# A change to a kernel

A Trainium2 kernel in raw Bass. Each change is traced through the code before it is run; then its result is given, and at the end why.

## The inputs

From the reference program:

~~~python
D_MODEL = 1024
BATCH = 1
SEQ = 512
DEPTH = 2
DEC_BATCH = 8
DEC_SEQ = 1
PAST_LEN = 2048
PAGE_SIZE = 128
EPS = 1e-6
N_SUB = 3
MACARON_W = 0.5
D_FF = 2816
HG_HEADS = 8
HG_KEY = 128
HG_VAL = 128
HG_WIDTH = HG_HEADS * HG_VAL
HG_CHUNK = 64
SSM_HEADS = 16
SSM_HEAD_DIM = 64
SSM_INNER = SSM_HEADS * SSM_HEAD_DIM
SSM_GROUPS = 4
SSM_STATE = 128
SSM_CONV = 4
SSM_CONV_CH = SSM_INNER + 2 * SSM_GROUPS * SSM_STATE
SSM_CHUNK = 64
AB_SIZES = (HG_HEADS * HG_KEY, HG_HEADS * HG_KEY, HG_WIDTH, HG_WIDTH, SSM_INNER, SSM_CONV_CH, SSM_HEADS)
AB_IN = sum(AB_SIZES)
AB_OUT = HG_WIDTH + SSM_INNER
MLA_HEADS = 16
MLA_Q_RANK = 512
MLA_KV_RANK = 256
MLA_NOPE = 128
MLA_ROPE = 64
MLA_V = 128
MLA_SCALE = (MLA_NOPE + MLA_ROPE) ** -0.5
ROPE_THETA = 10000.0
Q_BLOCK = 128
kernel_name = "hgrn2_ssd_mla_macaron_adaln_step"
F32 = jnp.float32
~~~

The reference program's inputs, by name, type and shape:

~~~text
x_prompt: float32 [1, 512, 1024]
x_sample: float32 [8, 1, 1024]
c_prompt: float32 [1, 1024]
c_sample: float32 [8, 1024]
state_hgrn: float32 [8, 8, 128, 128]
state_ssm: float32 [8, 16, 128, 64]
state_conv: float32 [8, 3, 2048]
cache_ckv: float32 [160, 128, 256]
cache_kpe: float32 [160, 128, 64]
page_table: int32 [8, 16]
ada_w: float32 [2, 1024, 9216]
ada_b: float32 [2, 9216]
norm_pre: float32 [2, 3, 1024]
norm_post: float32 [2, 3, 1024]
ffn_wg: float32 [2, 2, 1024, 2816]
ffn_wu: float32 [2, 2, 1024, 2816]
ffn_wd: float32 [2, 2, 2816, 1024]
w_in_ab: float32 [1024, 7184]
w_out_ab: float32 [2048, 1024]
hg_lb_logits: float32 [3, 1024]
hg_norm: float32 [1024]
ssm_conv_w: float32 [4, 2048]
ssm_conv_b: float32 [2048]
ssm_dt_bias: float32 [16]
ssm_a_log: float32 [16]
ssm_d: float32 [16]
ssm_norm: float32 [1024]
mla_w_dq: float32 [1024, 512]
mla_g_q: float32 [512]
mla_w_uq: float32 [512, 3072]
mla_w_dkv: float32 [1024, 320]
mla_g_kv: float32 [256]
mla_w_uk: float32 [256, 16, 128]
mla_w_uv: float32 [256, 16, 128]
mla_w_o: float32 [2048, 1024]
~~~

## The kernel

This version passes the check below. Parts that the changes do not touch are left out, as marked.

~~~python
from contextlib import ExitStack
import numpy as np
import concourse.bass as bass
from concourse import mybir
F32 = mybir.dt.float32
I32 = mybir.dt.int32
ALU = mybir.AluOpType
ACT = mybir.ActivationFunctionType
AX_X = mybir.AxisListType.X
P = 128
D = 1024
DC = D // P
NP_ = 512
NB = 8
T = NP_ + NB
HT = T // 2
FC = 2816 // P
NSEQ = 1 + NB
NMOD = 3 * DC
EPS = 1e-6
CH = 128
NCH = NP_ // CH
LEVELS = (64, 32, 16, 8, 4, 2, 1)
HG = 8
SG_ = 4
GH = 4
HD = 64
MH = 16
RC = 2
ROPE = 64
# ... lines 31 to 36 stand in the diff
_at = 0
# ... lines 38 to 42 left out
def constants():
# ... lines 44 to 59 left out
    half = ROPE // 2
# ... lines 61 to 68 left out
    own = np.full((16, NB, NB), NEG)
# ... lines 70 to 75 left out
    return t, masks
# ... lines 77 to 83 stand in the diff
            if sub != 1:
                LOADS["up", s] = n
# ... lines 86 to 102 left out
def build_program(nc, A, O):
    ctx = ExitStack()
    with ctx:
        def sb(name, shape, dt=F32):
            return ctx.enter_context(nc.sbuf_tensor(name, shape, dt))
        def sem(name):
            return ctx.enter_context(nc.semaphore(name))
        PS = ctx.enter_context(nc.psum_tensor("PS", [P, 8, 512], F32))
        CT = sb("consts", [P, N_CONST])
        MSK = sb("level_masks", [P, len(LEVELS), P], I32)
        X = sb("residual", [P, DC, T])
        H = sb("hidden", [P, DC, T])
        Y = sb("sub_out", [P, DC, T])
        R = sb("inv_rms", [P, T])
        MOD = sb("modulation", [P, NMOD, NSEQ])
        AM = sb("pre_scale", [P, DC, NSEQ])
        GM = sb("post_scale", [P, DC, NSEQ])
# ... lines 120 to 130 stand in the diff
        IDENT, ONES = const("ident"), const("ones")
        class Arena:
            def __init__(self, t, start=0):
                self.t, self.at = t, start
            def take(self, *shape, rows=P):
                n = int(np.prod(shape))
                ap = self.t[0:rows, self.at:self.at + n]
                self.at += n
                assert self.at <= self.t.shape[1], self.at
                if len(shape) == 1:
                    return ap
                names = "abcd"[:len(shape)]
                return ap.rearrange(f"p ({' '.join(names)}) -> p {' '.join(names)}",
                                    **{k: v for k, v in zip(names, shape)})
        ar = Arena(BIG)
        GU = ar.take(FC, T)
        SILU = ar.take(2, T)
        ar = Arena(BIG)
# ... lines 149 to 168 left out
        yar = Arena(Y[:].rearrange("p a b -> p (a b)"))
# ... lines 170 to 172 left out
        ar = Arena(BIG, mix0)
# ... lines 174 to 206 left out
        yar = Arena(Y[:].rearrange("p a b -> p (a b)"))
# ... lines 208 to 211 left out
        ar = Arena(BIG, mix0)
# ... lines 213 to 215 left out
        KPE = ar.take(T)
        QL = ar.take(RC, MH, NB)
        QPS = ar.take(MH, NB, rows=ROPE)
# ... lines 219 to 231 left out
        SNB = ar.take(2, 4)
# ... lines 233 to 254 stand in the diff
        sums_ready = sem("sums_ready")
# ... lines 256 to 259 left out
        gu_ready = sem("gu_ready")
        silu_ready = sem("silu_ready")
        gu_taken = sem("gu_taken")
        y_ready = sem("y_ready")
# ... lines 264 to 270 stand in the diff
        h_exp = sem("h_exp")
# ... lines 272 to 301 left out
        g_proj = sem("g_proj")
# ... lines 303 to 338 left out
        m_proj = sem("m_proj")
# ... lines 340 to 354 left out
        p_k = sem("p_k")
# ... lines 356 to 360 left out
        p_pt = sem("p_pt")
# ... lines 362 to 369 stand in the diff
        b_ex = sem("b_ex")
        b_pn = sem("b_pn")
        b_pt = sem("b_pt")
        b_ptc = sem("b_ptc")
        b_o = sem("b_o")
# ... lines 375 to 377 left out
        def fencer(eng):
            state = [0]
            def fence():
                state[0] += 1
                eng.drain().then_inc(stage_done, 1)
                eng.wait_ge(stage_done, 3 * state[0])
            return fence
        def pair(bank, cols=HT, rows=P):
# ... lines 386 to 388 left out
        def apart(eng):
            eng.sem_inc(wait_passed, 1)
        def w_ready(pe, base, i, jj):
            slot = (base + jj) % 2
            pe.wait_ge(w_arrived[slot], i * 16 + 16 * ((base + jj) // 2 + 1))
            return slot
        @block.sync
        def _(sp):
            sp.dma_start(CT[:, :], A["const"]).then_inc(const_in, 16)
            sp.dma_start(MSK[:, :, :], A["masks"]).then_inc(const_in, 16)
            sp.dma_start(X[:, :, :], A["x"]).then_inc(const_in, 16)
            sp.dma_start(CS[:, :, :], A["c"]).then_inc(const_in, 16)
            sp.dma_start(ADB[:, :, :], A["ada_b"]).then_inc(const_in, 16)
            sp.dma_start(NPRE[:, :, :], A["norm_pre"]).then_inc(const_in, 16)
            sp.dma_start(NPOST[:, :, :], A["norm_post"]).then_inc(const_in, 16)
            sp.dma_start(TABLE[:, :], A["page_table"]).then_inc(const_in, 16)
            def load(base, i, jj, tiles, src):
                slot = (base + jj) % 2
                sp.wait_ge(w_free, i * 2 + (base + jj + 1))
                sp.dma_start(W[:, slot, 0:tiles * P], src).then_inc(w_arrived[slot], 16)
# ... lines 409 to 413 left out
            def down(s, src, tiles, first):
                base = LOADS["down", s]
# ... lines 416 to 421 stand in the diff
                if layer == 0:
                    with sp.Fori(0, HG) as h:
# ... lines 424 to 429 left out
                else:
                    base = LOADS["latent"]
                    load(base, 0, 0, 16, A["mla_dq"][0])
                    load(base, 0, 1, 16, A["mla_dq"][1])
                    load(base, 0, 2, 24, A["mla_dkv"])
# ... lines 435 to 448 stand in the diff
                ffn_up(layer * 3 + 2, layer * 2 + 1)
                down(layer * 3 + 2, A["ffn_wd"], FC, (layer * 2 + 1) * DC)
        @block.gpsimd
# ... lines 452 to 465 stand in the diff
            with pool.Fori(0, HG) as h:
                pool.wait_ge(h_done, h + 1)
                apart(pool)
                pool.dma_start(S0, A["state_hgrn"][h]).then_inc(s_loaded, 16)
                pool.wait_ge(h_s, h + 1)
                apart(pool)
                pool.dma_start(O["hgrn_prompt"][h], ST[:, NCH - 1, :]).then_inc(out_stored, 16)
                pool.wait_ge(s_new, h + 1)
                apart(pool)
# ... lines 475 to 481 stand in the diff
                pool.wait_ge(g_done, g + 1)
                apart(pool)
                pool.dma_start(STC, A["state_conv"][g]).then_inc(st_in, 16)
                pool.dma_start(SM0, A["state_ssm"][g]).then_inc(st_in, 16)
# ... lines 486 to 495 left out
                apart(pool)
# ... lines 497 to 513 stand in the diff
        @block.tensor
        def _(pe):
            fence = fencer(pe)
            pe.sem_inc(w_free, 2)
# ... lines 518 to 524 left out
            def tiles(slot, first, n):
# ... lines 526 to 540 stand in the diff
                product(0, [ONES] * DC, rows_of(Y, DC)).then_inc(sums_ready, 1)
# ... lines 542 to 545 left out
            def ffn_up(s, n):
                base = LOADS["up", s]
                with pe.Fori(0, FC // 2) as i:
                    for jj in range(2):
                        slot = w_ready(pe, base, i, jj)
                        pe.wait_ge(gu_taken, i * 2 + (n * FC + jj + 1))
# ... lines 552 to 559 stand in the diff
                with pe.Fori(0, DC // 2) as i:
                    for jj in range(2):
# ... lines 562 to 569 stand in the diff
                with pe.Fori(0, HG) as h:
                    pe.wait_ge(h_done, h + 1)
# ... lines 572 to 579 stand in the diff
                    for c in range(NCH):
                        for k in range(DC):
                            pe.matmul(PS[:, 6, c * P:(c + 1) * P], H[:, k, c * CH:(c + 1) * CH], wi[k],
                                      start=(k == 0), stop=(k == DC - 1))
# ... lines 584 to 591 stand in the diff
                                         const("sel", NB)[:, b * P:(b + 1) * P], VS, start=True, stop=True)
# ... lines 593 to 597 left out
                    for n in range(1 + len(LEVELS)):
# ... lines 599 to 601 left out
                        for c in range(NCH):
                            cc = slice(c * CH, (c + 1) * CH)
# ... lines 604 to 615 left out
                    for c in range(NCH):
                        cc = slice(c * CH, (c + 1) * CH)
# ... lines 618 to 629 left out
            def ssm():
                fence()
                pe.wait_ge(g_in, 80)
                product(0, [DTW[:, k, :] for k in range(DC)], rows_of(H, DC), rows=16).then_inc(d_pe, 1)
# ... lines 634 to 637 left out
                pe.transpose(PS[0:NB, 3, 0:16], DT[:, NP_:T], IDENT[0:16, 0:16]).then_inc(d_pe, 1)
                fence()
                with pe.Fori(0, SG_) as g:
                    pe.wait_ge(g_done, g + 1)
# ... lines 642 to 656 stand in the diff
                        for x in range(2):
# ... lines 658 to 672 left out
                    for c in range(NCH):
                        cc = slice(c * CH, (c + 1) * CH)
# ... lines 675 to 688 left out
                    for j in range(GH):
                        lo = (j % 2) * HD
                        for c in range(NCH):
                            cc = slice(c * CH, (c + 1) * CH)
# ... lines 693 to 707 left out
            def mla():
                base = LOADS["latent"]
                for c in range(4):
# ... lines 711 to 724 stand in the diff
                product(0, [ONES] * 2, rows_of(QN, 2)).then_inc(m_ss, 1)
                product(2, [const("perm")], [QR]).then_inc(m_perm, 1)
# ... lines 727 to 731 left out
                def head_pair(i, jj):
                    n = i * 2 + jj
                    slot = w_ready(pe, LOADS["pairs"], i, jj)
                    pe.wait_ge(p_oc, n * 2 + 2)
                    for c in range(3):
                        product(2 * c, tiles(slot, 4 * ((c + 2) % 3), 4), rows_of(CQ, 4)).then_inc(p_q, 1)
                    pe.wait_ge(p_qc, n * 3 + 3)
                    product(0, [const("perm")], [QR]).then_inc(p_perm, 1)
# ... lines 740 to 753 left out
                    for hh in range(2):
                        for k in range(RC):
# ... lines 756 to 763 stand in the diff
                    pe.wait_ge(p_vc, n + 1)
# ... lines 765 to 772 left out
                    for hh in range(2):
# ... lines 774 to 780 left out
                        for kb in range(4):
# ... lines 782 to 819 stand in the diff
                    for k in range(RC):
                        last = pe.matmul(PS[:, 0, hh * NB:(hh + 1) * NB], W[:, slot, (k * 8 + hh) * P:(k * 8 + hh + 1) * P],
# ... lines 822 to 824 left out
                pe.sem_inc(w_free, 1)
                slot = w_ready(pe, LOADS["uv"], 0, 1)
# ... lines 827 to 832 left out
                pe.sem_inc(w_free, 1)
# ... lines 834 to 841 stand in the diff
                    ssm()
# ... lines 843 to 851 left out
        def _(act):
# ... lines 853 to 856 left out
            def pre_norm(s):
                for c in range(DC):
                    act.activation(Y[:, c, :], X[:, c, :], ACT.Square).then_inc(pre_sq, 1)
                root(2 * s + 1)
                for c in range(DC):
                    act.wait_ge(xr_ready, s * DC + c + 1)
                    act.activation(H[:, c, 0:NP_], H[:, c, 0:NP_], ACT.Identity, bias=MOD[:, c, 0:1],
                                   scale=AM[:, c, 0:1])
# ... lines 865 to 868 left out
            def ffn_up(n):
# ... lines 870 to 881 stand in the diff
            def hgrn():
                act.wait_ge(lb_exp, 1)
                act.activation(LB, LB, ACT.Exp).then_inc(lb_exp, 1)
                fence()
# ... lines 886 to 893 stand in the diff
                    act.activation(BB, FG[:, 0:NP_], ACT.Ln).then_inc(h_lf, 1)
                    act.wait_ge(h_d, h * 9 + 1)
                    act.activation(EB, BB, ACT.Exp).then_inc(h_ex, 1)
                    act.wait_ge(h_d, h * 9 + 2)
                    act.activation(KD, KD, ACT.Exp).then_inc(h_ex, 1)
                    for n in range(len(LEVELS)):
                        act.wait_ge(h_d, h * 9 + (3 + n))
                        act.activation(DL[:, n, :], DL[:, n, :], ACT.Exp).then_inc(h_ex, 1)
                    act.wait_ge(h_kt, h + 1)
                    act.activation(KDT.rearrange("p a b -> p (a b)"), PS[:, 4, :], ACT.Copy).then_inc(h_kdt, 1)
# ... lines 904 to 909 left out
                    act.activation(R[:, :], R[:, :], ACT.Exp, scale=-0.5).then_inc(h_r, 1)
                fence()
            def ssm():
# ... lines 913 to 915 left out
                act.activation(SMS[:, 2:3], SMS[:, 1:2], ACT.Exp).then_inc(d_act, 1)
# ... lines 917 to 923 left out
                with act.Fori(0, SG_) as g:
# ... lines 925 to 936 stand in the diff
                    act.wait_ge(g_xt, g + 1)
                    act.activation(EA.rearrange("p a b -> p (a b)"), PS[:, 7, 256:256 + GH * NB], ACT.Exp)
                    act.wait_ge(g_bc, g + 1)
                    for j in range(GH):
                        act.activation(CEX[:, j, :], PS[:, j, :], ACT.Exp).then_inc(g_bcx, 1)
                    act.wait_ge(g_wl, g + 1)
                    act.activation(WL.rearrange("p a b -> p (a b)"), WL.rearrange("p a b -> p (a b)"), ACT.Exp)
                    act.activation(EL.rearrange("p a b -> p (a b)"), EL.rearrange("p a b -> p (a b)"),
                                   ACT.Exp).then_inc(g_wle, 1)
                    for j in range(GH):
                        act.wait_ge(g_seg, g * 4 + (j + 1))
                        act.activation(SEG[:, j, :], SEG[:, j, :], ACT.Exp).then_inc(g_sege, 1)
# ... lines 949 to 955 left out
                    act.activation(R[:, :], R[:, :], ACT.Exp, scale=-0.5).then_inc(g_r, 1)
                fence()
# ... lines 958 to 963 stand in the diff
                    act.wait_ge(m_proj, 5 + c)
# ... lines 965 to 970 stand in the diff
                    act.activation(R[:, :], R[:, :], ACT.Sqrt).then_inc(m_root, 1)
# ... lines 972 to 974 left out
                with act.Fori(0, MH // 4) as i:
                    for jj in range(2):
                        n = i * 2 + jj
                        for c in range(3):
                            act.wait_ge(p_q, n * 3 + (c + 1))
                            dst = QR if c == 0 else QN[:, c - 1, :]
                            act.activation(two(dst), pair(2 * c), ACT.Copy).then_inc(p_qc, 1)
                        act.wait_ge(p_v, n + 1)
# ... lines 983 to 988 stand in the diff
                                nk = (qb + 1) * P
                                act.wait_ge(p_mx, n * 8 + (hh * 4 + qb + 1))
                                act.activation(PR[:, hh, qb, 0:nk], PS[:, 4 * hh + qb, 0:nk], ACT.Exp,
                                               bias=SNB[:, hh, qb:qb + 1], scale=SCALE,
                                               accum_out=SRS[:, hh, qb:qb + 1]).then_inc(p_pr, 1)
                        for hh in range(2):
# ... lines 995 to 997 left out
                            for kb in range(4):
                                last = act.activation(PTR[:, kb, 0:NP_ - kb * P], PS[:, 4 * hh + kb, 0:NP_ - kb * P],
                                                      ACT.Copy)
                            last.then_inc(p_ptc, 1)
# ... lines 1002 to 1017 stand in the diff
                    act.activation(OC[:, 8 * n:8 * n + 8, NP_:T],
                                   PS[:, n, 0:8 * NB].rearrange("p (a b) -> p a b", a=8), ACT.Copy)
                fence()
# ... lines 1021 to 1028 stand in the diff
                    ssm()
# ... lines 1030 to 1035 left out
        @block.vector
# ... lines 1037 to 1043 stand in the diff
            dve.sem_inc(h_done, 1)
            dve.sem_inc(h_ptk, 4)
            def bcast(ap, axis, n):
                ap = ap.unsqueeze(axis)
                shape = list(ap.shape)
# ... lines 1049 to 1059 stand in the diff
                ts(two(R[:, :]), pair(0), 1.0 / width, EPS, ALU.mult, ALU.add).then_inc(var_ready, 1)
# ... lines 1061 to 1313 left out
            def mla():
# ... lines 1315 to 1334 left out
                with dve.Fori(0, MH // 4) as i:
                    for jj in range(2):
# ... lines 1337 to 1356 left out
                        for hh in range(2):
                            for qb in range(4):
                                nk = (qb + 1) * P
                                dve.wait_ge(p_pr, n * 8 + (hh * 4 + qb + 1))
                                dve.reciprocal(SRI[:, hh, qb:qb + 1], SRS[:, hh, qb:qb + 1])
                                dve.drain()
                                ts(PR[:, hh, qb, 0:nk], PR[:, hh, qb, 0:nk], SRI[:, hh, qb:qb + 1], None, ALU.mult)\
                                    .then_inc(p_pn, 1)
# ... lines 1365 to 1388 stand in the diff
                fence()
                fence()
            def rotate(dst):
                bank = 2 if dst is KPE else 0
                tt(two(TMP), pair(bank), two(const("sin")), ALU.mult)
                tt(dst, QR, const("cos"), ALU.mult)
                dve.drain()
                return tt(dst, dst, TMP, ALU.add)
            dve.wait_ge(const_in, 128)
# ... lines 1398 to 1405 stand in the diff
                    ssm()
                elif s == 4:
# ... lines 1408 to 1414 stand in the diff
def _lay_out(v):
    cat = np.concatenate
    c = np.ascontiguousarray
    out = {}
    out["const"], out["masks"] = constants()
# ... lines 1420 to 1426 stand in the diff
    g, u = (v[n].reshape(4, DC, P, FC, P).transpose(0, 3, 2, 1, 4).reshape(4 * FC, P, DC * P)
# ... lines 1428 to 1435 left out
    cc = _tiled(w[:, 6656:7168], DC, SG_)
    out["w_hgrn"] = np.stack([cat([q, f], axis=2), cat([i, gate], axis=2)], axis=1).reshape(2 * HG, P, 2 * DC * P)
    out["w_ssm"] = np.stack([cat([xs[0::2], xs[1::2], b], axis=2), cat([cc, z[0::2], z[1::2]], axis=2)],
                            axis=1).reshape(2 * SG_, P, 3 * DC * P)
# ... lines 1440 to 1449 left out
        return cat([xs, bc], axis=2).transpose(1, 3, 2, 0)
# ... lines 1451 to 1468 left out
    out["mla_uv"] = v["mla_w_uv"].reshape(RC, P, 2, 8 * P).transpose(2, 1, 0, 3).reshape(2, P, 16 * P)
    out["mla_wo"] = _tiled(v["mla_w_o"], 16, DC).reshape(DC, P, 16 * P)
# ... lines 1471 to 1479 stand in the diff
_OUTS = {"y": (P, DC, T), "hgrn_prompt": (HG, P, P), "hgrn_sample": (HG, P, NB, P),
         "ssm_prompt": (SG_, P, GH, HD), "ssm_sample": (SG_, P, NB, GH, HD),
         "conv_prompt": (SG_, P, 4, 3), "conv_sample": (SG_, P, 4, 3, NB), "ckv": (P, RC, T), "kpe": (ROPE, T)}
def kernel(**inputs):
# ... lines 1484 to 1488 left out
    A = {n: nc.dram_tensor(f"in_{n}", a.shape, _mybir.dt.from_np(a.dtype), kind="ExternalInput").ap()
# ... lines 1490 to 1495 left out
    ckv = o["ckv"].transpose(2, 1, 0).reshape(T, RC * P)
    kpe = o["kpe"].T
    def rows(a):
# ... lines 1499 to 1508 left out
~~~

## The check

Each version is built for the chip and then run in the instruction-level simulator with its race detector on. The run must end, and the outputs must be finite and agree with the reference within bounds. A version can fail by a data race, a semaphore race, a deadlock, NaN or inf, wrong values, a read of memory that it has not written, or a refusal by the build. The simulator fills memory that was never written with NaN and refuses most reads of bytes that still belong to an earlier tile.

## Change 1, to the kernel above

~~~diff
--- before.py
+++ after.py
@@ -31,6 +31,7 @@
 PAGE = 128
 NPAGE = 16
 PAST = PAGE * NPAGE
+PAGE_W = 4 * PAGE + 64
 SCALE = float((128 + 64) ** -0.5)
 NEG = -1e30
 _COLS = {}
@@ -77,7 +78,8 @@
 WS = 24
 LOADS = {}
 def _plan():
-    n = 0
+    LOADS["mod"] = 0
+    n = NMOD // 3
     for layer in range(2):
         for sub in range(3):
             s = layer * 3 + sub
@@ -120,11 +122,11 @@
         CS = sb("silu_c", [P, DC, NSEQ])
         CE = sb("exp_c", [P, DC, NSEQ])
         W = sb("weight_ring", [P, 2, WS * P])
-        AD = sb("ada_ring", [P, 4, DC * P])
+        AD = sb("ada_chunks", [P, 3 * DC * P])
         ADB = sb("ada_bias", [P, 6, NMOD])
         NPRE = sb("norm_pre", [P, 6, DC])
         NPOST = sb("norm_post", [P, 6, DC])
-        BIG = sb("arena", [P, 22400])
+        BIG = sb("arena", [P, 23600])
         def const(name, rows=P):
             a0, a1 = _COLS[name]
             return CT[0:rows, a0:a1]
@@ -233,22 +235,24 @@
         SRS = ar.take(2, 4)
         SRI = ar.take(2, 4)
         ar = Arena(BIG, mla0)
-        KT = ar.take(RC, PAST)
-        KN_ = ar.take(NPAGE, RC * P)
         QLB = ar.take(RC, MH)
-        QPB = ar.take(MH, rows=ROPE)
+        QPB = ar.take(MH)
+        RDG = ar.take(MH, rows=MH)
         PTD = ar.take(NPAGE + 1, MH)
-        DST = ar.take(8, rows=MH)
+        DST = ar.take(12, rows=MH)
+        PD = ar.take(PAST + NB, rows=MH)
         har = Arena(H[:].rearrange("p a b -> p (a b)"))
-        KPT = har.take(PAST, rows=ROPE)
-        PD = har.take(PAST + NB, rows=MH)
+        yar = Arena(Y[:].rearrange("p a b -> p (a b)"))
+        PAGES = [[ar.take(PAGE_W) for _ in range(NPAGE)],
+                 [har.take(PAGE_W) for _ in range(7)] + [yar.take(PAGE_W) for _ in range(7)]
+                 + [ar.take(PAGE_W) for _ in range(2)]]
         TABLE = sb("page_table", [1, NB * NPAGE], I32)
         stage_done = sem("stage_done")
         const_in = sem("const_in")
         wait_passed = sem("wait_passed")
         w_arrived = [sem("w_arrived0"), sem("w_arrived1")]
         w_free = sem("w_free")
-        ada_arrived = [sem(f"ada_arrived{c}") for c in range(4)]
+        ada_arrived = sem("ada_arrived")
         mod_ready = sem("mod_ready")
         mod_taken = sem("mod_taken")
         pre_sq = sem("pre_sq")
@@ -264,7 +268,7 @@
         y_taken = sem("y_taken")
         out_stored = sem("out_stored")
         c_exp = sem("c_exp")
-        N_FENCES = 37
+        N_FENCES = 32
         vec_in = sem("vec_in")
         lb_exp = sem("lb_exp")
         h_proj = sem("h_proj")
@@ -362,8 +366,8 @@
         p_ptc = sem("p_ptc")
         p_o = sem("p_o")
         p_oc = sem("p_oc")
-        k_in = sem("k_in")
-        k_free = sem("k_free")
+        k_in = [sem("k_in0"), sem("k_in1")]
+        k_free = [sem("k_free0"), sem("k_free1")]
         b_q = sem("b_q")
         b_sc = sem("b_sc")
         b_mx = sem("b_mx")
@@ -416,6 +420,12 @@
                 with sp.Fori(0, DC // 2) as i:
                     for jj in range(2):
                         load(base, i, jj, tiles, src[i * 2 + (first + jj)])
+                        if s < 5:
+                            sp.wait_ge(mod_taken, i * 6 + ((s + 1) * NMOD + 3 * jj + 3))
+                            sp.dma_start(AD[:, :], A["ada_w"][i * 2 + ((s + 1) * 8 + jj)]).then_inc(ada_arrived, 16)
+            with sp.Fori(0, NMOD // 6) as i:
+                for jj in range(2):
+                    load(0, i, jj, 24, A["ada_w"][i * 2 + jj])
             for layer in range(2):
                 ffn_up(layer * 3, layer * 2)
                 down(layer * 3, A["ffn_wd"], FC, layer * 2 * DC)
@@ -435,14 +445,13 @@
                     with sp.Fori(0, MH // 4) as i:
                         for jj in range(2):
                             load(LOADS["pairs"], i, jj, 24, A["mla_pairs"][i * 2 + jj])
-                    with sp.Fori(0, NB) as b:
-                        sp.wait_ge(k_free, b + 1)
-                        for pg in range(NPAGE):
-                            page = sp.value_load(TABLE[0:1, bass.ds(b * NPAGE + pg, 1)], min_val=0,
-                                                 max_val=A["ckvT"].shape[0] - 1)
-                            sp.dma_start(KT[:, :, pg * PAGE:(pg + 1) * PAGE], A["ckvT"][page]).then_inc(k_in, 16)
-                            sp.dma_start(KN_[:, pg, :], A["ckv"][page]).then_inc(k_in, 16)
-                            sp.dma_start(KPT[:, pg * PAGE:(pg + 1) * PAGE], A["kpeT"][page]).then_inc(k_in, 16)
+                    with sp.Fori(0, NB // 2) as b:
+                        for bb in range(2):
+                            sp.wait_ge(k_free[bb], b + 1)
+                            for pg in range(NPAGE):
+                                page = sp.value_load(TABLE[0:1, bass.ds(b * (2 * NPAGE) + (bb * NPAGE + pg), 1)],
+                                                     min_val=0, max_val=A["pages"].shape[0] - 1)
+                                sp.dma_start(PAGES[bb][pg], A["pages"][page]).then_inc(k_in[bb], 16)
                     load(LOADS["uv"], 0, 0, 16, A["mla_uv"][0])
                     load(LOADS["uv"], 0, 1, 16, A["mla_uv"][1])
                     down(4, A["mla_wo"], 16, 0)
@@ -452,14 +461,6 @@
         def _(pool):
             pool.sem_inc(s_stored, 1)
             pool.sem_inc(st_ok, 1)
-            def ada(s):
-                with pool.Fori(0, NMOD // 4) as i:
-                    for c in range(4):
-                        pool.wait_ge(mod_taken, i * 4 + (s * NMOD + c + 1))
-                        apart(pool)
-                        pool.dma_start(AD[:, c, :], A["ada_w"][i * 4 + (s * NMOD + c)]).then_inc(ada_arrived[c], 16)
-            ada(0)
-            ada(1)
             pool.wait_ge(stage_done, 3 * 5)
             pool.dma_start(LB, A["lb_logits"]).then_inc(vec_in, 16)
             pool.dma_start(HVEC[:, 2, :], A["hg_norm"]).then_inc(vec_in, 16)
@@ -475,7 +476,7 @@
                 pool.dma_start(O["hgrn_sample"][h], S0).then_inc(out_stored, 16)
                 pool.wait_ge(out_stored, h * 32 + 32)
                 pool.sem_inc(s_stored, 1)
-            pool.wait_ge(stage_done, 3 * 9)
+            pool.wait_ge(stage_done, 3 * 8)
             for dst, name in ((CW, "conv_w"), (DSK, "ssm_d"), (SNW, "ssm_norm"), (DTW, "w_dt"), (SMS[:, 0:2], "ssm_small")):
                 pool.dma_start(dst, A[name]).then_inc(g_in, 16)
             with pool.Fori(0, SG_) as g:
@@ -497,17 +498,13 @@
                 pool.dma_start(O["ssm_sample"][g], SM0).then_inc(st_out, 16)
                 pool.wait_ge(st_out, g * 80 + 80)
                 pool.sem_inc(st_ok, 1)
-            ada(2)
-            ada(3)
-            pool.wait_ge(stage_done, 3 * 24)
+            pool.wait_ge(stage_done, 3 * 21)
             pool.dma_start(GQ, A["mla_gq"]).then_inc(m_cks, 16)
             pool.dma_start(GKV, A["mla_gkv"]).then_inc(m_cks, 16)
-            ada(4)
             pool.wait_ge(m_norm, 3)
             pool.dma_start(O["ckv"], CKV).then_inc(out_stored, 16)
             pool.dma_start(O["kpe"], KPE[0:ROPE, :]).then_inc(out_stored, 16)
             pool.wait_ge(out_stored, 32 * HG + 32)
-            ada(5)
             pool.wait_ge(stage_done, 3 * N_FENCES)
             pool.dma_start(O["y"], X[:, :, :]).then_inc(out_stored, 16)
             pool.wait_ge(out_stored, 32 * HG + 48)
@@ -526,15 +523,18 @@
                 return [W[:, slot, (first + k) * P:(first + k + 1) * P] for k in range(n)]
             def rows_of(buf, n):
                 return [buf[:, k, :] for k in range(n)]
-            def modulation(s):
-                with pe.Fori(0, NMOD // 4) as i:
-                    for c in range(4):
-                        pe.wait_ge(ada_arrived[c], i * 16 + (16 * 6 * s + 16))
-                        pe.wait_ge(mod_taken, i * 4 + (s * NMOD + c + 1))
-                        for k in range(DC):
-                            last = pe.matmul(PS[:, 4 + c, 0:NSEQ], AD[:, c, k * P:(k + 1) * P],
-                                             CS[:, k, :], start=(k == 0), stop=(k == DC - 1))
-                        last.then_inc(mod_ready, 1)
+            def mod_chunks(s, i, jj, tile):
+                for c in range(3):
+                    pe.wait_ge(mod_taken, i * 6 + (s * NMOD + 3 * jj + c + 1))
+                    for k in range(DC):
+                        last = pe.matmul(PS[:, 4 + c, 0:NSEQ], tile(c * DC + k), CS[:, k, :],
+                                         start=(k == 0), stop=(k == DC - 1))
+                    last.then_inc(mod_ready, 1)
+            def modulation():
+                with pe.Fori(0, NMOD // 6) as i:
+                    for jj in range(2):
+                        slot = w_ready(pe, LOADS["mod"], i, jj)
+                        mod_chunks(0, i, jj, lambda t: W[:, slot, t * P:(t + 1) * P])
                 fence()
             def pre_norm(s):
                 pe.wait_ge(pre_sq, DC * (s + 1))
@@ -552,8 +552,6 @@
                         product(4 * jj, tiles(slot, 0, DC), rows_of(H, DC))
                         last = product(4 * jj + 2, tiles(slot, DC, DC), rows_of(H, DC))
                         last.then_inc(gu_ready, 1)
-                        pe.wait_ge(gu_ready, i * 2 + (n * FC + jj + 1))
-                        pe.sem_inc(w_free, 1)
                 fence()
             def down(s, src, nk):
                 base = LOADS["down", s]
@@ -562,8 +560,9 @@
                         slot = w_ready(pe, base, i, jj)
                         pe.wait_ge(y_taken, i * 2 + (s * DC + jj + 1))
                         product(2 * jj, tiles(slot, 0, nk), rows_of(src, nk)).then_inc(y_ready, 1)
-                        pe.wait_ge(y_ready, i * 2 + (s * DC + jj + 1))
-                        pe.sem_inc(w_free, 1)
+                        if s < 5:
+                            pe.wait_ge(ada_arrived, i * 32 + (16 * (8 * s + jj + 1)))
+                            mod_chunks(s + 1, i, jj, lambda t: AD[:, t * P:(t + 1) * P])
                 fence()
             def hgrn():
                 fence()
@@ -572,8 +571,6 @@
                     slot = w_ready(pe, LOADS["hgrn"], h, 0)
                     product(0, tiles(slot, 0, DC), rows_of(H, DC)).then_inc(h_proj, 1)
                     product(2, tiles(slot, DC, DC), rows_of(H, DC)).then_inc(h_proj, 1)
-                    pe.wait_ge(h_proj, h * 4 + 2)
-                    pe.sem_inc(w_free, 1)
                     slot = w_ready(pe, LOADS["hgrn"], h, 1)
                     product(4, tiles(slot, DC, DC), rows_of(H, DC)).then_inc(h_proj, 1)
                     wi = tiles(slot, 0, DC)
@@ -584,8 +581,6 @@
                     for k in range(DC):
                         last = pe.matmul(PS[0:NB, 7, 0:P], H[:, k, NP_:T], wi[k], start=(k == 0), stop=(k == DC - 1))
                     last.then_inc(h_proj, 1)
-                    pe.wait_ge(h_proj, h * 4 + 4)
-                    pe.sem_inc(w_free, 1)
                     pe.wait_ge(h_v, h + 1)
                     for b in range(NB):
                         last = pe.matmul(PS[:, 6 + b // 4, (b % 4) * P:(b % 4 + 1) * P],
@@ -642,15 +637,11 @@
                     slot = w_ready(pe, LOADS["ssm"], g, 0)
                     for c in range(3):
                         product(2 * c, tiles(slot, c * DC, DC), rows_of(H, DC)).then_inc(g_proj, 1)
-                    pe.wait_ge(g_proj, g * 6 + 3)
-                    pe.sem_inc(w_free, 1)
                     slot = w_ready(pe, LOADS["ssm"], g, 1)
                     product(6, tiles(slot, 0, DC), rows_of(H, DC)).then_inc(g_proj, 1)
                     for c in range(2):
                         pe.wait_ge(g_raw, g * 4 + (c + 1))
                         product(2 * c, tiles(slot, (c + 1) * DC, DC), rows_of(H, DC)).then_inc(g_proj, 1)
-                    pe.wait_ge(g_proj, g * 6 + 6)
-                    pe.sem_inc(w_free, 1)
                     pe.wait_ge(g_x, g + 1)
                     pe.wait_ge(g_raw, g * 4 + 4)
                     for c in range(NCH):
@@ -711,14 +702,10 @@
                     if c % 2 == 0:
                         slot = w_ready(pe, base, 0, c // 2)
                     product(2 * c, tiles(slot, (c % 2) * DC, DC), rows_of(H, DC)).then_inc(m_proj, 1)
-                pe.wait_ge(m_proj, 4)
-                pe.sem_inc(w_free, 2)
                 slot = w_ready(pe, base, 0, 2)
                 for c in range(3):
                     pe.wait_ge(m_copy, c + 2)
                     product(2 * (c + 1), tiles(slot, c * DC, DC), rows_of(H, DC)).then_inc(m_proj, 1)
-                pe.wait_ge(m_proj, 7)
-                pe.sem_inc(w_free, 1)
                 product(0, [ONES] * 4, rows_of(Y[:, 4:8, :], 4)).then_inc(m_ss, 1)
                 pe.wait_ge(m_copy, 7)
                 pe.wait_ge(m_var, 1)
@@ -756,8 +743,6 @@
                             last = pe.matmul(PS[:, 4 + hh, :], uk[hh * 2 + k], CKV[:, k, 0:NP_],
                                              start=(k == 0), stop=(k == RC - 1))
                     last.then_inc(p_k, 1)
-                    pe.wait_ge(p_k, n + 1)
-                    pe.sem_inc(w_free, 1)
                     pe.wait_ge(p_kc, n + 1)
                     pe.wait_ge(p_qp, n + 1)
                     pe.wait_ge(p_qlt, n + 1)
@@ -782,38 +767,49 @@
                             last = pe.matmul(PS[:, 4 * hh, kb * P:NP_], VT[:, kb, hh, :], PTR[:, kb, 0:NP_ - kb * P],
                                              start=(kb == 0), stop=(kb == 3))
                         last.then_inc(p_o, 1)
-                with pe.Fori(0, MH // 4) as i:
-                    for jj in range(2):
-                        head_pair(i, jj)
-                fence()
-                pe.sem_inc(k_free, 1)
-                with pe.Fori(0, NB) as b:
+                def decode(b2, bb):
+                    b = b2 * 2 + bb
                     pe.wait_ge(b_q, b + 1)
-                    pe.wait_ge(k_in, b * (48 * NPAGE) + 48 * NPAGE)
+                    pe.wait_ge(k_in[bb], b2 * (16 * NPAGE) + 16 * NPAGE)
                     for kb in range(4):
-                        cc = slice(kb * 512, (kb + 1) * 512)
-                        for r in range(RC):
-                            pe.matmul(PS[0:MH, kb, :], QLB[:, r, :], KT[:, r, cc], start=(r == 0), stop=False)
-                        last = pe.matmul(PS[0:MH, kb, :], QPB, KPT[:, cc], start=False, stop=True)
+                        for pg in range(4 * kb, 4 * kb + 4):
+                            page = PAGES[bb][pg]
+                            out = PS[0:MH, kb, (pg % 4) * PAGE:(pg % 4 + 1) * PAGE]
+                            for r in range(RC):
+                                pe.matmul(out, QLB[:, r, :], page[:, r * PAGE:(r + 1) * PAGE],
+                                          start=(r == 0), stop=False)
+                            for half in range(2):
+                                rows = slice(half * ROPE, (half + 1) * ROPE)
+                                last = pe.matmul(out[:, half * 64:half * 64 + 64], QPB[rows, :],
+                                                 page[rows, 4 * PAGE:4 * PAGE + 64], start=False, stop=(half == 1))
+                        last.then_inc(b_sc, 1)
                     for r in range(RC):
                         pe.matmul(PS[0:MH, 4, 0:NB], QLB[:, r, :], CKV[:, r, NP_:T], start=(r == 0), stop=False)
-                    pe.matmul(PS[0:MH, 4, 0:NB], QPB, KPE[0:ROPE, NP_:T], start=False, stop=True).then_inc(b_sc, 1)
+                    pe.matmul(PS[0:MH, 4, 0:NB], QPB[0:ROPE, :], KPE[0:ROPE, NP_:T], start=False, stop=True)\
+                        .then_inc(b_sc, 1)
                     pe.wait_ge(b_pn, b + 1)
-                    apart(pe)
                     for pg in range(NPAGE):
-                        pe.transpose(PS[:, 5, pg * MH:(pg + 1) * MH], PD[:, pg * PAGE:(pg + 1) * PAGE],
-                                     IDENT[0:MH, 0:MH])
-                    pe.transpose(PS[0:NB, 6, 0:MH], PD[:, PAST:PAST + NB], IDENT[0:MH, 0:MH]).then_inc(b_pt, 1)
+                        pe.matmul(PS[:, 5, pg * MH:(pg + 1) * MH], PD[:, pg * PAGE:(pg + 1) * PAGE], RDG,
+                                  start=True, stop=True)
+                    pe.matmul(PS[0:NB, 6, 0:MH], PD[:, PAST:PAST + NB], RDG, start=True, stop=True).then_inc(b_pt, 1)
                     pe.wait_ge(b_ptc, b + 1)
                     for r in range(RC):
                         for pg in range(NPAGE):
-                            pe.matmul(PS[:, 7, r * MH:(r + 1) * MH], KN_[:, pg, r * P:(r + 1) * P], PTD[:, pg, :],
+                            pe.matmul(PS[:, 7, r * MH:(r + 1) * MH],
+                                      PAGES[bb][pg][:, (2 + r) * PAGE:(3 + r) * PAGE], PTD[:, pg, :],
                                       start=(pg == 0), stop=False)
                         last = pe.matmul(PS[:, 7, r * MH:(r + 1) * MH], CKVS[:, r, :], PTD[0:NB, NPAGE, :],
                                          start=False, stop=True)
                     last.then_inc(b_o, 1)
-                    pe.wait_ge(b_o, b + 1)
-                    pe.sem_inc(k_free, 1)
+                with pe.Fori(0, MH // 4) as i:
+                    for jj in range(2):
+                        head_pair(i, jj)
+                fence()
+                for bb in range(2):
+                    pe.sem_inc(k_free[bb], 1)
+                with pe.Fori(0, NB // 2) as b2:
+                    for bb in range(2):
+                        decode(b2, bb)
                 fence()
                 slot = w_ready(pe, LOADS["uv"], 0, 0)
                 for hh in range(8):
@@ -834,8 +830,8 @@
                 fence()
             pe.wait_ge(const_in, 128)
             pe.wait_ge(c_exp, 2)
+            modulation()
             for s in range(6):
-                modulation(s)
                 pre_norm(s)
                 if s == 1:
                     hgrn()
@@ -870,12 +866,14 @@
                 with act.Fori(0, FC // 2) as i:
                     for jj in range(2):
                         act.wait_ge(gu_ready, i * 2 + (n * FC + jj + 1))
+                        act.sem_inc(w_free, 1)
                         act.activation(two(SILU[:, jj, :]), pair(4 * jj), ACT.Silu).then_inc(silu_ready, 1)
                 fence()
             def down(s):
                 with act.Fori(0, DC // 2) as i:
                     for jj in range(2):
                         act.wait_ge(y_ready, i * 2 + (s * DC + jj + 1))
+                        act.sem_inc(w_free, 1)
                         act.activation(two(Y[:, i * 2 + jj, :]), pair(2 * jj), ACT.Copy)
                         act.activation(two(H[:, i * 2 + jj, :]), pair(2 * jj), ACT.Square).then_inc(y_taken, 1)
                 fence()
@@ -886,8 +884,11 @@
                 with act.Fori(0, HG) as h:
                     for n, dst in enumerate((E1, E2, E3)):
                         act.wait_ge(h_proj, h * 4 + (n + 1))
+                        if n == 1:
+                            act.sem_inc(w_free, 1)
                         act.activation(two(dst), pair(2 * n), ACT.Exp, scale=-1.0).then_inc(h_exp, 1)
                     act.wait_ge(h_proj, h * 4 + 4)
+                    act.sem_inc(w_free, 1)
                     act.activation(VV.rearrange("p a b -> p (a b)"), PS[:, 6, :], ACT.Copy)
                     act.activation(VS, PS[0:NB, 7, 0:P], ACT.Copy).then_inc(h_v, 1)
                     act.wait_ge(h_f, h + 1)
@@ -925,12 +926,16 @@
                     act.wait_ge(st_ok, g + 1)
                     for c in range(4):
                         act.wait_ge(g_proj, g * 6 + (c + 1))
+                        if c == 2:
+                            act.sem_inc(w_free, 1)
                         act.activation(two(XR[:, c, :]), pair(2 * c), ACT.Copy).then_inc(g_raw, 1)
                     act.wait_ge(g_conv, g + 1)
                     act.activation(EV.rearrange("p a b -> p (a b)"), CV.rearrange("p a b -> p (a b)"), ACT.Exp,
                                    scale=-1.0).then_inc(g_cexp, 1)
                     for z in range(2):
                         act.wait_ge(g_proj, g * 6 + (5 + z))
+                        if z == 1:
+                            act.sem_inc(w_free, 1)
                         act.activation(two(GZ[:, z, :]), pair(2 * z), ACT.Exp, scale=-1.0).then_inc(g_zexp, 1)
                     act.wait_ge(g_tr, g + 1)
                     act.activation(BTK.rearrange("p a b -> p (a b)"), PS[:, 6, :], ACT.Copy).then_inc(g_btk, 1)
@@ -958,6 +963,8 @@
             def mla():
                 for c in range(4):
                     act.wait_ge(m_proj, c + 1)
+                    if c % 2:
+                        act.sem_inc(w_free, 1)
                     act.activation(two(CQ[:, c, :]), pair(2 * c), ACT.Copy)
                     act.activation(two(Y[:, 4 + c, :]), pair(2 * c), ACT.Square).then_inc(m_copy, 1)
                 for c in range(RC):
@@ -965,6 +972,7 @@
                     act.activation(two(CKV[:, c, :]), pair(2 * c + 2), ACT.Copy)
                     act.activation(two(QN[:, c, :]), pair(2 * c + 2), ACT.Square).then_inc(m_copy, 1)
                 act.wait_ge(m_proj, 7)
+                act.sem_inc(w_free, 1)
                 act.activation(two(QR), pair(6), ACT.Copy).then_inc(m_copy, 1)
                 for n in range(2):
                     act.wait_ge(m_var, n + 1)
@@ -983,6 +991,7 @@
                         act.activation(VT.rearrange("p a b c -> p (a b c)").rearrange("p (a b) -> p a b", a=2),
                                        PS[:, 6:8, :], ACT.Copy).then_inc(p_vc, 1)
                         act.wait_ge(p_k, n + 1)
+                        act.sem_inc(w_free, 1)
                         act.activation(KN, PS[:, 4:6, :], ACT.Copy).then_inc(p_kc, 1)
                         for hh in range(2):
                             for qb in range(4):
@@ -1002,16 +1011,21 @@
                             act.wait_ge(p_o, n * 2 + (hh + 1))
                             act.activation(OC[:, n * 2 + hh, 0:NP_], PS[:, 4 * hh, :], ACT.Copy).then_inc(p_oc, 1)
                 fence()
-                with act.Fori(0, NB) as b:
-                    act.wait_ge(b_mx, b + 1)
-                    act.activation(PD[:, 0:PAST].rearrange("p (a b) -> p a b", a=4), PS[0:MH, 0:4, :], ACT.Exp,
-                                   bias=DST[:, 3:4], scale=SCALE, accum_out=DST[:, 4:5])
-                    act.activation(PD[:, PAST:PAST + NB], PS[0:MH, 4, 0:NB], ACT.Exp, bias=DST[:, 3:4], scale=SCALE,
-                                   accum_out=DST[:, 5:6])
-                    act.drain().then_inc(b_ex, 1)
-                    act.wait_ge(b_pt, b + 1)
-                    act.activation(PTD[:, 0:NPAGE, :].rearrange("p a b -> p (a b)"), PS[:, 5, 0:NPAGE * MH], ACT.Copy)
-                    act.activation(PTD[0:NB, NPAGE, :], PS[0:NB, 6, 0:MH], ACT.Copy).then_inc(b_ptc, 1)
+                with act.Fori(0, NB // 2) as b2:
+                    for bb in range(2):
+                        b = b2 * 2 + bb
+                        act.wait_ge(b_mx, b + 1)
+                        act.activation(PD[:, 0:PAST].rearrange("p (a b) -> p a b", a=4), PS[0:MH, 0:4, :], ACT.Exp,
+                                       bias=DST[:, 6:7], scale=SCALE, accum_out=DST[:, 7:8])
+                        act.activation(PD[:, PAST:PAST + NB], PD[:, PAST:PAST + NB], ACT.Exp, bias=DST[:, 6:7],
+                                       scale=SCALE, accum_out=DST[:, 8:9])
+                        act.drain().then_inc(b_ex, 1)
+                        act.wait_ge(b_pt, b + 1)
+                        act.activation(PTD[:, 0:NPAGE, :].rearrange("p a b -> p (a b)"), PS[:, 5, 0:NPAGE * MH],
+                                       ACT.Copy)
+                        act.activation(PTD[0:NB, NPAGE, :], PS[0:NB, 6, 0:MH], ACT.Copy).then_inc(b_ptc, 1)
+                        act.wait_ge(b_o, b + 1)
+                        act.sem_inc(k_free[bb], 1)
                 fence()
                 act.wait_ge(u_o, 2)
                 for n in range(2):
@@ -1021,8 +1035,8 @@
             act.wait_ge(const_in, 128)
             act.activation(CE[:, :, :].rearrange("p a b -> p (a b)"), CS[:, :, :].rearrange("p a b -> p (a b)"),
                            ACT.Exp, scale=-1.0).then_inc(c_exp, 1)
+            fence()
             for s in range(6):
-                fence()
                 pre_norm(s)
                 if s == 1:
                     hgrn()
@@ -1037,7 +1051,7 @@
         def _(dve):
             fence = fencer(dve)
             tt, ts, stt = dve.tensor_tensor, dve.tensor_scalar, dve.scalar_tensor_tensor
-            dve.sem_inc(mod_taken, 4)
+            dve.sem_inc(mod_taken, 3)
             dve.sem_inc(gu_taken, 2)
             dve.sem_inc(y_taken, 2)
             dve.sem_inc(p_oc, 2)
@@ -1049,11 +1063,13 @@
                 shape[axis] = n
                 return ap.to_broadcast(shape)
             def modulation(s):
-                with dve.Fori(0, NMOD // 4) as i:
-                    for c in range(4):
-                        dve.wait_ge(mod_ready, i * 4 + (s * NMOD + c + 1))
-                        ts(MOD[:, i * 4 + c, :], PS[:, 4 + c, 0:NSEQ], ADB[:, s, bass.ds(i * 4 + c, 1)], None,
+                with dve.Fori(0, NMOD // 6) as i:
+                    for c in range(6):
+                        dve.wait_ge(mod_ready, i * 6 + (s * NMOD + c + 1))
+                        ts(MOD[:, i * 6 + c, :], PS[:, 4 + c % 3, 0:NSEQ], ADB[:, s, bass.ds(i * 6 + c, 1)], None,
                            ALU.add).then_inc(mod_taken, 1)
+                        if s == 0 and c % 3 == 2:
+                            dve.sem_inc(w_free, 1)
                 fence()
             def inv_rms(q, width):
                 dve.wait_ge(sums_ready, q)
@@ -1365,24 +1381,26 @@
                 fence()
                 with dve.Fori(0, NB) as b:
                     dve.tensor_copy(QLB, QL[:, :, :, b])
-                    dve.tensor_copy(QPB, QPS[:, :, b])
+                    dve.tensor_copy(QPB[0:ROPE, :], QPS[:, :, b])
+                    dve.tensor_copy(QPB[ROPE:P, :], QPS[:, :, b])
                     dve.drain().then_inc(b_q, 1)
-                    dve.wait_ge(b_sc, b + 1)
-                    tt(PS[0:MH, 4, 0:NB], PS[0:MH, 4, 0:NB], const("own", MH)[:, bass.ds(b * NB, NB)], ALU.add)
-                    dve.tensor_reduce(DST[:, 0:1], PS[0:MH, 0:4, :], mybir.AxisListType.XY, ALU.max)
+                    for kb in range(4):
+                        dve.wait_ge(b_sc, b * 5 + (kb + 1))
+                        dve.reduce_max(DST[:, kb:kb + 1], PS[0:MH, kb, :], AX_X)
+                    dve.wait_ge(b_sc, b * 5 + 5)
+                    tt(PD[:, PAST:PAST + NB], PS[0:MH, 4, 0:NB], const("own", MH)[:, bass.ds(b * NB, NB)], ALU.add)
                     dve.drain()
-                    dve.reduce_max(DST[:, 1:2], PS[0:MH, 4, 0:NB], AX_X)
+                    dve.reduce_max(DST[:, 4:5], PD[:, PAST:PAST + NB], AX_X)
                     dve.drain()
-                    tt(DST[:, 2:3], DST[:, 0:1], DST[:, 1:2], ALU.max)
+                    dve.reduce_max(DST[:, 5:6], DST[:, 0:5], AX_X)
                     dve.drain()
-                    ts(DST[:, 3:4], DST[:, 2:3], -SCALE, None, ALU.mult).then_inc(b_mx, 1)
+                    ts(DST[:, 6:7], DST[:, 5:6], -SCALE, None, ALU.mult).then_inc(b_mx, 1)
                     dve.wait_ge(b_ex, b + 1)
-                    tt(DST[:, 6:7], DST[:, 4:5], DST[:, 5:6], ALU.add)
+                    tt(DST[:, 9:10], DST[:, 7:8], DST[:, 8:9], ALU.add)
                     dve.drain()
-                    dve.reciprocal(DST[:, 7:8], DST[:, 6:7])
+                    dve.reciprocal(DST[:, 10:11], DST[:, 9:10])
                     dve.drain()
-                    ts(PD, PD, DST[:, 7:8], None, ALU.mult)
-                    dve.drain().then_inc(b_pn, 1)
+                    ts(RDG, IDENT[0:MH, 0:MH], DST[:, 10:11], None, ALU.mult).then_inc(b_pn, 1)
                     dve.wait_ge(b_o, b + 1)
                     dve.tensor_copy(OL[:, :, :, b], PS[:, 7, 0:RC * MH].rearrange("p (a b) -> p a b", a=RC))
                     dve.drain().then_inc(b_oc, 1)
@@ -1398,8 +1416,8 @@
             dve.wait_ge(c_exp, 1)
             sigmoid(CE[:, :, :])
             tt(CS[:, :, :], CS[:, :, :], CE[:, :, :], ALU.mult).then_inc(c_exp, 1)
+            modulation(0)
             for s in range(6):
-                modulation(s)
                 pre_norm(s)
                 if s == 1:
                     hgrn()
@@ -1408,7 +1426,10 @@
                     mla()
                 else:
                     ffn_up((0, None, 1, 2, None, 3)[s])
-                fence()
+                if s < 5:
+                    modulation(s + 1)
+                else:
+                    fence()
                 post_norm(s)
 def _tiled(w, k, n):
     return w.reshape(k, P, n, P).transpose(2, 1, 0, 3)
@@ -1420,7 +1441,7 @@
     x = cat([v["x_prompt"][0], v["x_sample"][:, 0]])
     out["x"] = x.T.reshape(DC, P, T).transpose(1, 0, 2)
     out["c"] = cat([v["c_prompt"], v["c_sample"]]).T.reshape(DC, P, NSEQ).transpose(1, 0, 2)
-    out["ada_w"] = v["ada_w"].reshape(2, DC, P, 72, P).transpose(0, 3, 2, 1, 4).reshape(144, P, DC * P)
+    out["ada_w"] = v["ada_w"].reshape(2, DC, P, 24, 3, P).transpose(0, 3, 2, 4, 1, 5).reshape(48, P, 3 * DC * P)
     out["ada_b"] = v["ada_b"].reshape(6, NMOD, P).transpose(2, 0, 1)
     out["norm_pre"] = v["norm_pre"].reshape(6, DC, P).transpose(2, 0, 1)
     out["norm_post"] = v["norm_post"].reshape(6, DC, P).transpose(2, 0, 1)
@@ -1471,9 +1492,9 @@
     out["mla_gq"] = v["mla_g_q"].reshape(4, P).T
     out["mla_gkv"] = v["mla_g_kv"].reshape(RC, P).T
     n_phys = v["cache_ckv"].shape[0]
-    out["ckv"] = v["cache_ckv"]
-    out["ckvT"] = v["cache_ckv"].reshape(n_phys, PAGE, RC, P).transpose(0, 3, 2, 1)
-    out["kpeT"] = v["cache_kpe"].transpose(0, 2, 1)
+    latent_t = v["cache_ckv"].reshape(n_phys, PAGE, RC, P).transpose(0, 3, 2, 1).reshape(n_phys, P, RC * PAGE)
+    rope_t = v["cache_kpe"].reshape(n_phys, 2, 64, ROPE).transpose(0, 1, 3, 2).reshape(n_phys, P, 64)
+    out["pages"] = cat([latent_t, v["cache_ckv"], rope_t], axis=2)
     out["page_table"] = v["page_table"].reshape(1, -1)
     shapes = {"mla_dq": (2, P, 16 * P), "mla_dkv": (P, 24 * P)}
     return {n: c(a).reshape(shapes.get(n, a.shape)) for n, a in out.items()}
~~~

### Trace

1. Hunks in order.
- `PAGE_W` = 576. `LOADS["mod"]=0`, so every later load base shifts by 8.
- AD becomes one buffer of 3072 columns; BIG goes from 22400 to 23600.
- Decode buffers are re-cut: QPB gets 128 rows, RDG is new, DST has 12 columns, PD moves to BIG, PAGES has two sets over BIG, H and Y.
- `ada_arrived` becomes one semaphore; `k_in` and `k_free` become pairs; `N_FENCES` goes from 37 to 32.
- SP: AD loads inside `down`, modulation loads for sub 0 through W, page DMAs in two sets. Pool: `ada` removed, stage counts 9→8 and 24→21.
- PE: `mod_chunks` on banks 4-6; `w_free` releases removed; `decode` rewritten.
- ACT: takes over the `w_free` and `k_free` increments; decode in pairs. DVE: `modulation` by six, new maxima, RDG. Host: new `ada_w` and `pages` layouts.

2. W ring, start. Load n waits `w_free >= n+1`; PE gives 2. Modulation has 4 trips of 2 loads, n = 0..7. Load 2 waits for 3, which DVE gives by `if s == 0 and c % 3 == 2` after `mod_ready` 3, so all 24 matmuls on slot 0 are done. DVE gives 8 in all, so `w_free` is 10 and load 8 (base 8) needs 9. The shift of 8 is even, so slots and `w_arrived` counts stay consistent.

3. W ring, later. Does an ACT release come too early?
- FFN waits for `gu_ready`, on the last product of the slot.
- HGRN releases at `h_proj` 2 and 4; the second slot's final `wi` matmul carries the fourth increment.
- SSM releases at `g_proj` 3 and 6; MLA at `m_proj` 2, 4 and 7; pairs at `p_k`.

Each count is the last read of that slot by PE. The removed PE waits were on PE's own increments, and their releases all have ACT or DVE counterparts.

4. Can `w_free` be met by unordered increments? DVE's last one precedes the fence that ends `modulation(0)`; ACT starts after it. ACT's last pair release precedes the head-pair fence, and PE's two `uv` increments come after the decode fence; ACT's next is in `down(4)`, past another fence. One order only.

5. AD. SP waits `i*6 + ((s+1)*NMOD + 3*jj + 3)`. For s=0 the first trip waits for 27 = 3 initial + 24 taken; jj=1 waits for 30, the first three chunks taken; the last (i=3, jj=1) for 48. PE waits `ada_arrived` 16, 32, ..., 128; for s=1 it starts at 144. Only one AD DMA is in flight, because the next needs DVE to have taken the former's results. The shared semaphore is therefore not the in-flight trap that the Trainium skill describes under DMA.

6. Does this deadlock? PE in `down` needs W n, then AD n. SP issues W n, which waits for `w_free`, then AD n, blocked on DVE taking the three chunks of AD n-1. DVE reaches `modulation(s + 1)` in place of its old down fence, so it runs beside PE and ACT. The chain moves each trip.

7. Banks: `down` writes pairs 0-1 and 2-3, read by ACT; `mod_chunks` writes 4-6, read by DVE at `4 + c % 3`. Chunk n waits `mod_taken >= n+1`, so chunk n-3 has left that bank. No conflict.

8. Fences. One modulation fence remains; the other five merge into the down fences: 37-5 = 32. With five fences in sub 0 both before and after, Pool's first count of 5 stands; the removal in sub 1 makes 9 into 8, and three removals by the end of sub 3 make 24 into 21. ACT and PE drop the same five.

9. MOD is overwritten for s+1 before `post_norm(s)`. ACT's `pre_norm` read of MOD lies behind fences. GM is the separate `post_scale`, but the line that computes it is left out; if it were read from MOD inside `post_norm`, values would be wrong. The printed lines do not show that.

10. `ada_w`: the new order is (2, 24, P, 3, DC, P), 48 blocks of 3072 columns. `tile(c * DC + k)` picks chunk c, row block k; `(s+1)*8 + i*2 + jj` reaches 47. Correct.

11. Page regions. After `mla0` come 32+16+16+272+12+2056 = 2404, then 18·576 = 10368, 12772 in all; `mla0` is left out. Seven pages are 4032 columns, within the 4160 of H or Y. SP starts only after `pe.sem_inc(k_free[bb], 1)`, behind the head-pair fence, so scratch in H and Y used by the pairs is finished. Anything persistent at the left-out `yar` lines is not visible. SBUF growth is 4800-4096 = 704 bytes per partition; the total cannot be formed.

12. Page counts. Sixteen DMAs give 256; PE waits `b2*256+256` per set. `k_free[bb]` waits 1..4 and ACT adds one after `b_o`, after both uses of the page. Table indices run 0..127. SP now unrolls 32 `value_load` calls instead of 16; the registers these take are not shown.

13. Page contents: columns 0-255 latent transposed, 256-511 natural, 512-575 rope with partition `half*64 + rope`. PE reads `r*PAGE`, `(2+r)*PAGE`, and `page[rows, 4*PAGE:4*PAGE+64]` into token columns `half*64`. The pieces match the 128 tokens.

14. PSUM flags: page 0 opens with `start`, finishes all four matmuls, then page 1's `start` clears the bank's bits. Page 0's data stays, and nothing adds to it again. The first half lacks `stop`, which the Trainium skill's PSUM page says has no observable hardware effect.

15. The two rope halves use row tiles at 0 and 64 and write the same bank back to back. The PSUM page says different row tiles may not access one bank at once, and that software must synchronise them. The columns differ, but bank and quadrant are shared; no semaphore lies between. That is a chip hazard. Both are on one in-order PE queue and matmuls complete in order, so an access-order detector would see them ordered; whether the check models this overlap is not shown.

16. Decode handshake. `b_sc` is 1..5, then 6..10, and 36..40 for b=7. DVE reduces bank kb while PE fills others. Drains lie between each DST write and read; `b_mx` covers DST column 6 and PD's tail. ACT drains before `b_ex`; DVE makes RDG before `b_pn`, so PE sees PD and RDG. DVE waits `b_o` before rewriting QLB, QPB, RDG or PD, and `b_q` precedes PE's reuse of banks 0-4 and 7. `PD^T @ RDG` gives the normalised transpose, [128,16] and [8,16].

17. Operands: both QPB halves are written before `b_q`; the add has one PSUM input; PD's own scores are in SBUF, so ACT exponentiates them in place. Legal.

18. Weighing: no certain fault appears. The riskiest access is the pair of row-tile writes in step 15, a possible bank conflict if modelled; the GM computation and register use are unseen. For buffers, the riskiest reuse is H and Y by PAGES, closed by `pe.sem_inc(k_free[bb], 1)` after the fence. The forecast is that the version passes.

Verdict before the run: it passes the check (chance of passing: 72 in 100).

### Result

The version failed with a data race.

~~~text
PsumBankConflict: PSUM bank conflict (core 0): PE WRITE(PS) and the earlier PE WRITE(PS) both use PSUM bank 0, partitions 0-31, and nothing orders them: the earlier instruction is PE instruction #7324 and engine PE is only synchronized with PE instructions through #7321. PSUM collision: two Tensor Engine matmuls from different row tiles (stationary operands at SBUF partitions 0 and 64, tiling mode 64x32) write the same PSUM bank quadrant (partitions 0-15 and 0-15) without ordering. The PE array runs different row tiles of one tiling mode concurrently; on trn2 this is NRT error 1004 (PSUM_COLLISION) at 4 or more fp32 columns per matmul and silently wrong sums at 1-2 columns.
Prior Instruction I-3468 :  PE Matmult out=[dt.float32@PS_set:[[4096, 16], [1, 64]]] in=[dt.float32@arena_set+13698:[[23600, 64], [1, 64]], dt.float32@arena_set+10814:[[23600, 64], [1, 16]]] start_tensor_calc=False stop_tensor_calc=False tile_size=(64, 32) tile_position=(0, 0) 
Current Instruction I-3469 :  PE Matmult out=[dt.float32@PS_set+64:[[4096, 16], [1, 64]]] in=[dt.float32@arena_set+1524098:[[23600, 64], [1, 64]], dt.float32@arena_set+1521214:[[23600, 64], [1, 16]]] start_tensor_calc=False stop_tensor_calc=True tile_size=(64, 32) tile_position=(64, 0) 
  F
~~~

## Trying a fix

Step 15 found this fault: I-3468 and I-3469 are the two rope halves, at row positions 0 and 64, writing bank 0 partitions 0-15. The repair needs one row tile: contract all 128 rows against two zero-padded copies of QPB, without a wait per page.

~~~diff
--- before.py
+++ after.py
@@ -237,5 +237,5 @@
         ar = Arena(BIG, mla0)
         QLB = ar.take(RC, MH)
-        QPB = ar.take(MH)
+        QPB = ar.take(2, MH)
         RDG = ar.take(MH, rows=MH)
         PTD = ar.take(NPAGE + 1, MH)
@@ -780,11 +780,10 @@
                                           start=(r == 0), stop=False)
                             for half in range(2):
-                                rows = slice(half * ROPE, (half + 1) * ROPE)
-                                last = pe.matmul(out[:, half * 64:half * 64 + 64], QPB[rows, :],
-                                                 page[rows, 4 * PAGE:4 * PAGE + 64], start=False, stop=(half == 1))
+                                last = pe.matmul(out[:, half * 64:half * 64 + 64], QPB[:, half, :],
+                                                 page[:, 4 * PAGE:4 * PAGE + 64], start=False, stop=(half == 1))
                         last.then_inc(b_sc, 1)
                     for r in range(RC):
                         pe.matmul(PS[0:MH, 4, 0:NB], QLB[:, r, :], CKV[:, r, NP_:T], start=(r == 0), stop=False)
-                    pe.matmul(PS[0:MH, 4, 0:NB], QPB[0:ROPE, :], KPE[0:ROPE, NP_:T], start=False, stop=True)\
+                    pe.matmul(PS[0:MH, 4, 0:NB], QPB[0:ROPE, 0, :], KPE[0:ROPE, NP_:T], start=False, stop=True)\
                         .then_inc(b_sc, 1)
                     pe.wait_ge(b_pn, b + 1)
@@ -1380,8 +1379,10 @@
                                     .then_inc(p_pn, 1)
                 fence()
+                dve.memset(QPB[ROPE:P, 0, :], 0.0)
+                dve.memset(QPB[0:ROPE, 1, :], 0.0)
                 with dve.Fori(0, NB) as b:
                     dve.tensor_copy(QLB, QL[:, :, :, b])
-                    dve.tensor_copy(QPB[0:ROPE, :], QPS[:, :, b])
-                    dve.tensor_copy(QPB[ROPE:P, :], QPS[:, :, b])
+                    dve.tensor_copy(QPB[0:ROPE, 0, :], QPS[:, :, b])
+                    dve.tensor_copy(QPB[ROPE:P, 1, :], QPS[:, :, b])
                     dve.drain().then_inc(b_q, 1)
                     for kb in range(4):
~~~

Both rope products now span all 128 rows, so no second row tile remains; the zeros, written after the head-pair fence and drained before `b_q`, cancel the other half. QPB at 10814 puts `mla0` at 10782; 10782 + 12772 + 16 = 23570 fits 23600. What remains is whatever the early stop hid: the unseen GM line, the tail of the run and the values. Chance of passing: 80 in 100.

The patched version failed with a data race.

~~~text
RaceCondition: Single-core race (core 0)
WRITE(arena) without proper synchronization with prior op READ(arena) that updates out_stored to 272, but this WRITE only waited on out_stored >= 256. The prior op is SDMA packets on SWDGE queue 0 (qPoolDynamic) engines 0,1,2,3,4,5,6,7,8,9,10,11,12,13,14,15 (#61 on engine 0).
Prior Instruction I-1331 :  PL DMACopy wait:S[m_norm]>=3 out=[dt.float32@out_ckv_set:[[1040, 128], [1, 1040]]] in=[dt.float32@arena_set+8326:[[23600, 128], [1, 1040]]] queue=qPoolDynamic mode=Copy oob_is_err=True cce_op=AluOpType.bypass single_packet=False ant_dge_precooked=False  update:S[out_stored]+=16
Current Instruction I-7047 : DVE TensorTensor out=[dt.float32@arena_set:R[DVE_tmp_7052][[23600, 128], [1, 520]]] in=[dt.float32@PS_set+1024:[[4096, 128], [512, 2], [1, 260]], dt.float32@arena_set+11440:[[23600, 128], [1, 520]]] op=AluOpType.mult  update:S[gu_taken]++1
~~~

### A second try, on top of the first

The first fault is gone: the row tiles no longer collide, and the run reaches the FFN of sub 5, where a fault that it hid shows. I-1331 is Pool's store `O["ckv"]`, reading CKV at arena 8326. It raises `out_stored` from 32·8 = 256 to 272. I-7047 is DVE's write of GU, whose 22·520 = 11440 columns cover CKV, and KPE, which lies below `mla0` = 10782. DVE knows only 256. Pool does wait for 288, but the change removed `ada(5)` after it, whose weight loads carried that order through PE to DVE. A repair has to bring 288 to GU's writer. A DVE wait before the last fence of `mla` covers both stores and, by the fence, reaches PE and ACT as well.

~~~diff
--- before.py
+++ after.py
@@ -1407,4 +1407,5 @@
                     dve.drain().then_inc(b_oc, 1)
                 fence()
+                dve.wait_ge(out_stored, 32 * HG + 32)
                 fence()
             def rotate(dst):
~~~

288 is the full count of the HGRN stores and both latent stores, so the wait means that CKV and KPE have been read. Pool issues those stores after `m_norm` 3, without needing this DVE fence, so no deadlock arises. The `y` store raises the count only after all 32 fences, hence after the wait. The fence total is unchanged. The remaining risk is the end of the run and the comparison of values. Chance of passing: 85 in 100.

The patched version passed the check.

The passing run confirms both cures on the simulator, taken together; the patched version was not run on a chip. The first cure spends 16 more columns of `BIG` and multiplies zeros in the rope matmuls of the pages. The second holds PE and ACT as well as DVE at a fence until the latent stores finish. The page sets and the merged modulation stay. That the unseen line for GM is sound follows only from the values agreeing.

## Why change 1 failed

The deciding rule is in the message and in the PSUM page: different row tiles may not write one bank and quadrant at once, and software must order them. One PE queue does not. Before the change `KPT` and the `QPB` of decode had ROPE rows only, so the rope matmuls there all used the row tile at 0.

The second fault has its own rule: a compute instruction may overwrite a buffer that a DMA reads only if the DMA's completion has reached its engine. Pool's own wait on `out_stored` orders Pool alone until Pool signals another engine. The order inside a DMA ring does not help here either.

A chip would be harmed by the first fault: the PSUM page measured error 1004 at four or more fp32 columns, and these matmuls write 64. This kernel was not run on a chip.

The trace in hindsight. Step 15 reached the exact pair and called it "a chip hazard", then let it go: "an access-order detector would see them ordered; whether the check models this overlap is not shown". It assumed that in-order completion on one queue would count as order for the detector. The Trainium skill's TensorE page says that matmuls finish in order, yet tiles in different row groups overlap, starting about 4 ns apart.

Step 18 then weighed a fault present on every page of every trip as merely possible and ranked a pass above it.

Step 18 also named H and Y as the riskiest buffer reuse and missed the one that the second run reported. Step 1 lists "Pool: `ada` removed", but no step asked what those loads had ordered. `ada(5)` stood right after `pool.wait_ge(out_stored, 32 * HG + 32)`, and without it no printed line told another engine that the latent stores were done. The wait that the patched version adds on DVE closes that gap.

Steps 8 and 11 hold: the five fences dropped from 37 and the 12772 columns recount correctly from the printed lines.

To carry over. When a matmul is split into pieces of one tiling mode whose stationary operands start at different partitions such as 0 and 64, check that no two of these pieces write one PSUM bank and quadrant without a wait or an explicit drain that orders them; disjoint columns and a shared PE queue do not order them. When a load or another instruction that signals is removed, check which earlier completions it carried to the other engines.
